# Hybrid SSM and gated-MLP block with adaptive norm, prompt and sample

A Trainium2 kernel in Tile, and a series of changes to it. Each change is traced through the code, then its result is given.

The kernel walks the 4096-row prompt in 8 blocks of 512 rows, and one block also carries the 32-row sample stream. Each block projects the normalised input held in `hT` as an fp16 high and low part, runs the convolution and state recurrence for 8 head pairs and the gated spatial mixing for 8 groups, and leaves 16 `mix` tiles. Those tiles are rescaled and split to fp16 by `finalize_mix` and `mix_split`, and `out_proj` multiplies them with `w_out`, normalises, adds the residual and stores to `st.y` while the next block is under way, or after the loop for the last block. Delayed stages sit in `pend` and are issued by `tick()` in order of due time and then of queueing. TensorE accumulates in 8 rotating PSUM slots, the other engines work on tagged SBUF slots, and semaphores derived from tile accesses order producers and consumers.

## The inputs

The reference program's inputs, by name, type and shape:

~~~text
x_prompt: float32 [1, 4096, 1024]
x_sample: float32 [1, 32, 1024]
state_conv: float32 [1, 1, 3, 1536]
state_ssm: float32 [1, 1, 16, 64, 128]
c_prompt: float32 [1, 1024]
c_sample: float32 [1, 1024]
w_ada: float32 [1, 1024, 3072]
b_ada: float32 [1, 3072]
g_pre: float32 [1, 1024]
g_post: float32 [1, 1024]
w_in: float32 [1, 1024, 5648]
conv_w: float32 [1, 4, 1536]
conv_b: float32 [1, 1536]
dt_bias: float32 [1, 16]
a_log: float32 [1, 16]
d_skip: float32 [1, 16]
g_v: float32 [1, 1024]
beta_v: float32 [1, 1024]
w_s: float32 [1, 8, 128, 128]
b_s: float32 [1, 8, 128]
w_out: float32 [1, 2048, 1024]
~~~

## The kernel

This version passes the check below.

~~~python
import math
from contextlib import ExitStack
import concourse.bass as bass
import concourse.tile as tile
from concourse import mybir
from concourse._compat import with_exitstack
from concourse.masks import make_identity
F32 = mybir.dt.float32
F16 = mybir.dt.float16
BF16 = mybir.dt.bfloat16
I32 = mybir.dt.int32
AF = mybir.ActivationFunctionType
ALU = mybir.AluOpType
AX = mybir.AxisListType
P = 128
DM = 1024
KT = DM // P
HD = 64
NH = 16
EPS = 1e-6
B23 = float(2 ** 23)
RSQRT_MAGIC = float(0x5F3759DF)
OFF_Z, OFF_X, OFF_B, OFF_C, OFF_DT = 0, 1024, 2048, 2304, 2560
OFF_U, OFF_V, OFF_G = 2576, 3600, 4624
R_SH, R_SC, R_GP, R_CW, R_CB, R_BV, R_GV, R_D, R_C = 0, 8, 16, 24, 72, 84, 92, 100, 108
R_N = 124
class Work:
    pass
class Stream:
    def __init__(self, name, idx, x, y, T, Q):
        self.name, self.idx, self.x, self.y, self.T, self.Q = name, idx, x, y, T, Q
        self.nch = T // Q
@with_exitstack
def hybrid_step_kernel(ctx: ExitStack, tc: tile.TileContext, io: dict, out: list):
    nc = tc.nc
    (y_p, y_s, conv_p, ssm_p, conv_s, ssm_s, v_s_out) = out
    x_p = io["x_prompt"][0]
    x_s = io["x_sample"][0]
    w_in = io["w_in"][0]
    w_out = io["w_out"][0]
    w_ada = io["w_ada"][0]
    SEQ = x_p.shape[0]
    T = 512
    NB = SEQ // T
    SB = min(3, NB - 1)
    TS = x_s.shape[0]
    const = ctx.enter_context(tc.tile_pool(name="const", bufs=1))
    wk = ctx.enter_context(tc.tile_pool(name="wk", bufs=1))
    psp = ctx.enter_context(tc.tile_pool(name="psp", bufs=8, space=bass.MemoryType.PSUM))
    dram = ctx.enter_context(tc.tile_pool(name="dram", bufs=1, space=bass.MemoryType.DRAM))
    def psum(name="ps"):
        return psp.tile([P, 512], F32, tag="ps", name=name)
    def big(name):
        return wk.tile([P, DM], F32, tag="big", name=name, bufs=7)
    def wslot(shape, dt, name):
        return wk.tile(shape, dt, tag="w", name=name, bufs=5)
    def tmp2(st, name):
        return wk.tile([P, st.T], F32, tag="t2" + st.name, name=name, bufs=4 if st is prompt else 2)
    def small(shape, name, dt=F32, bufs=2):
        return wk.tile(shape, dt, tag="sm_" + name, name=name, bufs=bufs)
    pend = []
    clk = [0, 0]
    def later(lag, fn, *args):
        if lag == 0:
            fn(*args)
            return
        clk[1] += 1
        pend.append((clk[0] + lag, clk[1], fn, args))
    def tick():
        clk[0] += 1
        while True:
            due = sorted((p for p in pend if p[0] <= clk[0]), key=lambda p: p[:2])
            if not due:
                return
            pend.remove(due[0])
            due[0][2](*due[0][3])
    def drain():
        while pend:
            tick()
    def newton(dst, t, yi, a):
        nc.vector.tensor_single_scalar(yi, t.bitcast(I32), 1, op=ALU.logical_shift_right)
        nc.vector.tensor_scalar(yi, yi, -1.0, RSQRT_MAGIC, op0=ALU.mult, op1=ALU.add)
        y = yi.bitcast(F32)
        for it in range(3):
            nc.vector.tensor_mul(a, y, y)
            nc.vector.tensor_mul(a, a, t)
            nc.vector.tensor_scalar(a, a, -0.5, 1.5, op0=ALU.mult, op1=ALU.add)
            nc.vector.tensor_mul(dst if it == 2 else y, y, a)
    def pow2_of_ssq(ss, shape, tag, s_out, inv_out=None):
        h = small(shape, tag + "_h", I32, bufs=1)
        nc.vector.tensor_scalar_max(h.bitcast(F32), ss, 2.0 ** -60)
        nc.vector.tensor_single_scalar(h, h, 24, op=ALU.logical_shift_right)
        nc.vector.tensor_scalar(s_out.bitcast(I32), h, -B23, 204.0 * B23, op0=ALU.mult, op1=ALU.add)
        if inv_out is not None:
            nc.vector.tensor_scalar(inv_out.bitcast(I32), h, B23, 50.0 * B23, op0=ALU.mult, op1=ALU.add)
    ident = const.tile([P, P], F32, name="ident")
    make_identity(nc, ident)
    identb = const.tile([P, P], BF16, name="identb")
    nc.vector.tensor_copy(identb, ident)
    ones = const.tile([P, P], F32, name="ones")
    nc.vector.memset(ones, 1.0)
    tri = const.tile([P, P], F32, name="tri")
    nc.gpsimd.affine_select(tri, ones, pattern=[[1, P]], compare_op=ALU.is_ge, fill=0.0,
                            base=0, channel_multiplier=-1)
    selc = const.tile([48, NH], BF16, name="selc")
    nc.vector.tensor_tensor(selc, ident[0:48, 0:16], ident[0:48, 16:32], op=ALU.add)
    nc.vector.tensor_tensor(selc, selc, ident[0:48, 32:48], op=ALU.add)
    rows = big("rows")[:, 0:P]
    nc.vector.memset(rows, 0.0)
    b_ada = io["b_ada"][0].rearrange("(r c) -> r c", c=P)
    ld = nc.sync.dma_start
    ld(out=rows[R_C:R_C + 8], in_=io["c_prompt"][0].rearrange("(r c) -> r c", c=P))
    ld(out=rows[R_C + 8:R_C + 16], in_=io["c_sample"][0].rearrange("(r c) -> r c", c=P))
    ld(out=rows[R_SH:R_SH + 16], in_=b_ada[0:16])
    ld(out=rows[R_GP:R_GP + 8], in_=io["g_pre"][0].rearrange("(r c) -> r c", c=P))
    ld(out=rows[R_CW:R_CW + 48], in_=io["conv_w"][0].rearrange("k (r c) -> (k r) c", c=P))
    ld(out=rows[R_CB:R_CB + 12], in_=io["conv_b"][0].rearrange("(r c) -> r c", c=P))
    ld(out=rows[R_BV:R_BV + 8], in_=io["beta_v"][0].rearrange("(r c) -> r c", c=P))
    ld(out=rows[R_GV:R_GV + 8], in_=io["g_v"][0].rearrange("(r c) -> r c", c=P))
    dsk = small([NH // 2, 2], "dsk", bufs=1)
    ld(out=dsk, in_=io["d_skip"][0].rearrange("(j h) -> j h", h=2))
    drow = small([NH // 2, P], "drow", bufs=1)
    nc.vector.tensor_copy(drow.rearrange("j (h p) -> j h p", h=2),
                          dsk.unsqueeze(2).to_broadcast([NH // 2, 2, HD]))
    ld(out=rows[R_D:R_D + 8], in_=drow)
    ps = psum("ps_rows")
    nc.tensor.transpose(ps[:, 0:P], rows, ident)
    cols = const.tile([P, P], F32, name="cols")
    nc.vector.tensor_copy(cols, ps[:, 0:P])
    dtb = const.tile([P, NH], F32, name="dtb")
    ld(out=dtb, in_=io["dt_bias"].to_broadcast([P, NH]))
    a_bc = const.tile([P, NH], F32, name="a_bc")
    ld(out=a_bc, in_=io["a_log"].to_broadcast([P, NH]))
    nc.scalar.activation(a_bc, a_bc, AF.Exp)
    nc.vector.tensor_scalar_mul(a_bc, a_bc, -1.0)
    sc_c = const.tile([P, KT, 2], F32, name="sc_c")
    nc.scalar.activation(sc_c.rearrange("p k s -> p s k"),
                         cols[:, R_C:R_C + 16].rearrange("p (s k) -> p s k", s=2), AF.Silu)
    prompt = Stream("p", 0, x_p, y_p[0], T, P)
    sample = Stream("s", 1, x_s, y_s[0], TS, TS)
    def load_x(st, r0, n, name):
        t = big(name)
        nc.sync.dma_start(out=t[0:n], in_=st.x[r0:r0 + n, :])
        return t
    def phase_a_load(st, t0):
        st.nxt = []
        ssq = small([P, st.nch], "ssq" + st.name)
        for c in range(st.nch):
            xt = load_x(st, t0 + c * st.Q, st.Q, "xa")
            junk = tmp2(prompt, "junk").bitcast(BF16)
            nc.scalar.activation(junk[0:st.Q], xt[0:st.Q], AF.Square, accum_out=ssq[0:st.Q, c:c + 1])
            st.nxt.append(xt)
        t = small([P, st.nch], "rs_t" + st.name)
        nc.vector.tensor_scalar(t[0:st.Q], ssq[0:st.Q], 1.0 / DM, EPS, op0=ALU.mult, op1=ALU.add)
        r = small([P, st.nch], "rs_r" + st.name)
        rs = r[0:st.Q]
        yi = small([P, st.nch], "rs_y" + st.name, I32)[0:st.Q]
        a = small([P, st.nch], "rs_a" + st.name)[0:st.Q]
        newton(rs, t[0:st.Q], yi, a)
        for c in range(st.nch):
            xt = st.nxt[c][0:st.Q]
            nc.vector.tensor_scalar(xt, xt, rs[:, c:c + 1], None, op0=ALU.mult)
    def phase_a_tail(st, lags=None):
        hT = wk.tile([P, 2, KT, st.T], F16, tag="hT" + st.name, name="hT" + st.name,
                     bufs=2 if st is prompt else 1)
        st.hN = hT
        for kt in range(KT):
            if lags is None:
                phase_a_kt(st, hT, st.nxt, kt)
            else:
                later(lags[kt], phase_a_kt, st, hT, st.nxt, kt)
    def phase_a_kt(st, hT, nxt, kt):
        Q, Ts = st.Q, st.T
        ps = psum("ps_xT")
        for c in range(st.nch):
            nc.tensor.transpose(ps[:, c * Q:(c + 1) * Q], nxt[c][0:Q, kt * P:(kt + 1) * P], ident[0:Q, 0:Q])
        full = tmp2(st, "full")
        nc.vector.tensor_scalar(full, ps[:, 0:Ts], gcol[:, st.idx, kt:kt + 1],
                                scol[:, st.idx, kt:kt + 1], op0=ALU.mult, op1=ALU.add)
        nc.scalar.activation(hT[:, 0, kt, :], full, AF.Copy)
        nc.gpsimd.tensor_tensor(hT[:, 1, kt, :], full, hT[:, 0, kt, :], op=ALU.subtract)
    phase_a_load(prompt, 0)
    def mod_cols(part, ps):
        for kt in range(KT):
            wa = wslot([P, DM], F32, "wa")
            nc.sync.dma_start(out=wa, in_=w_ada[kt * P:(kt + 1) * P, part * DM:(part + 1) * DM])
            for ct in range(KT):
                nc.tensor.matmul(ps[:, ct * 2:ct * 2 + 2], wa[:, ct * P:(ct + 1) * P], sc_c[:, kt, :],
                                 start=(kt == 0 and ct == 0), stop=(kt == KT - 1 and ct == KT - 1))
    gcol = const.tile([P, 2, KT], F32, name="gcol")
    scol = const.tile([P, 2, KT], F32, name="scol")
    for part, dst, row in ((0, scol, R_SH), (1, gcol, R_SC)):
        ps = psum("ps_mod")
        mod_cols(part, ps)
        nc.vector.tensor_tensor(dst, ps[:, 0:2 * KT].rearrange("p (c s) -> p s c", s=2),
                                cols[:, row:row + KT].unsqueeze(1).to_broadcast([P, 2, KT]), op=ALU.add)
    nc.vector.scalar_tensor_tensor(gcol, gcol, 1.0,
                                   cols[:, R_GP:R_GP + KT].unsqueeze(1).to_broadcast([P, 2, KT]),
                                   op0=ALU.add, op1=ALU.mult)
    bnd = const.tile([P, 2, KT], F32, name="bnd")
    bnd2 = const.tile([P, 2, KT], F32, name="bnd2")
    nc.vector.tensor_scalar(bnd, gcol, math.sqrt(DM), None, op0=ALU.mult)
    nc.vector.tensor_single_scalar(bnd.bitcast(I32), bnd.bitcast(I32), 0x7FFFFFFF, op=ALU.bitwise_and)
    nc.vector.tensor_single_scalar(bnd2.bitcast(I32), scol.bitcast(I32), 0x7FFFFFFF, op=ALU.bitwise_and)
    nc.vector.tensor_tensor(bnd, bnd, bnd2, op=ALU.add)
    bmx = const.tile([P, 1], F32, name="bmx")
    nc.vector.tensor_reduce(bmx, bnd, axis=AX.XY, op=ALU.max)
    ps = psum("ps_bmx")
    nc.tensor.transpose(ps[0:1, 0:P], bmx, ident)
    bm1 = const.tile([1, 1], F32, name="bm1")
    nc.vector.tensor_reduce(bm1, ps[0:1, 0:P], axis=AX.X, op=ALU.max)
    nc.vector.tensor_scalar_max(bm1, bm1, 2.0 ** -40)
    ps = psum("ps_bm1")
    nc.tensor.matmul(ps[:, 0:1], ones[0:1, :], bm1, start=True, stop=True)
    e_i = const.tile([P, 1], I32, name="e_i")
    nc.vector.tensor_copy(e_i.bitcast(F32), ps[:, 0:1])
    nc.vector.tensor_single_scalar(e_i, e_i, 23, op=ALU.logical_shift_right)
    a_sc = const.tile([P, 1], F32, name="a_sc")
    a_inv = const.tile([P, 1], F32, name="a_inv")
    nc.vector.tensor_scalar(a_sc.bitcast(I32), e_i, -B23, (127.0 + 14 + 127) * B23, op0=ALU.mult, op1=ALU.add)
    nc.vector.tensor_scalar(a_inv.bitcast(I32), e_i, B23, -14.0 * B23, op0=ALU.mult, op1=ALU.add)
    nc.vector.tensor_scalar(gcol, gcol, a_sc, None, op0=ALU.mult)
    nc.vector.tensor_scalar(scol, scol, a_sc, None, op0=ALU.mult)
    phase_a_tail(prompt)
    NS = 36
    scw = const.tile([P, NS], F32, name="scw")
    T_B, T_C, T_X, T_Z, T_U, T_G = 0, 2, 4, 12, 20, 28
    offs = ([OFF_B + i * P for i in range(2)] + [OFF_C + i * P for i in range(2)] +
            [OFF_X + i * P for i in range(8)] + [OFF_Z + i * P for i in range(8)] +
            [OFF_U + i * P for i in range(8)] + [OFF_G + i * P for i in range(8)])
    w_dram = [dram.tile([P, 2 * KT * P], F16, name=f"wd{j}", tag=f"wd{j}") for j in range(NS)]
    v_dram = [dram.tile([P, 2048], F16, name=f"vd{j}", tag=f"vd{j}") for j in range(8)]
    o_dram = [dram.tile([P, 2048], F16, name=f"od{j}", tag=f"od{j}") for j in range(16)]
    w_in_v = w_in.rearrange("(kt p) n -> p kt n", p=P)
    def ssq_total(cols_ap, n, tag):
        ps = psum("ps_ssq")
        for i in range(n):
            nc.tensor.matmul(ps[:, 0:1], ones, cols_ap[:, i:i + 1], start=(i == 0), stop=(i == n - 1))
        return ps[:, 0:1]
    def split_w(dst_hi, dst_lo, wf, s):
        nc.scalar.activation(dst_hi, wf, AF.Identity, scale=s)
        nc.vector.scalar_tensor_tensor(dst_lo, wf, s, dst_hi, op0=ALU.mult, op1=ALU.subtract)
    def wtile(j, first):
        wt = wslot([P, 2, KT, P], F16, "wt")
        if not first:
            nc.sync.dma_start(out=wt.rearrange("p a k c -> p (a k c)"), in_=w_dram[j])
            return wt
        wf = wslot([P, KT, P], F32, "wf")
        nc.sync.dma_start(out=wf, in_=w_in_v[:, :, offs[j]:offs[j] + P])
        ss = small([P, 1], "wss")
        nc.scalar.activation(wt[:, 0].bitcast(BF16), wf, AF.Square, accum_out=ss)
        s = small([P, 1], "wsc")
        pow2_of_ssq(ssq_total(ss, 1, "w"), [P, 1], "wp", s, scw[:, j:j + 1])
        nc.vector.tensor_scalar(scw[:, j:j + 1], scw[:, j:j + 1], a_inv, None, op0=ALU.mult)
        split_w(wt[:, 0], wt[:, 1], wf, s)
        nc.gpsimd.dma_start(out=w_dram[j], in_=wt.rearrange("p a k c -> p (a k c)"))
        return wt
    wdt = const.tile([P, KT, 2 * NH], F16, name="wdt")
    sc_dt = const.tile([P, 1], F32, name="sc_dt")
    wdf = big("wdf")[:, 0:KT * NH].rearrange("p (k h) -> p k h", h=NH)
    nc.sync.dma_start(out=wdf, in_=w_in_v[:, :, OFF_DT:OFF_DT + NH])
    ss = small([P, 1], "wss")
    wdj = tmp2(prompt, "junk").bitcast(BF16)[:, 0:KT * NH]
    nc.scalar.activation(wdj, wdf.rearrange("p k h -> p (k h)"), AF.Square, accum_out=ss)
    s = small([P, 1], "wsc")
    pow2_of_ssq(ssq_total(ss, 1, "d"), [P, 1], "wp", s, sc_dt)
    nc.vector.tensor_scalar(sc_dt, sc_dt, a_inv, None, op0=ALU.mult)
    split_w(wdt[:, :, 0:NH], wdt[:, :, NH:2 * NH], wdf, s)
    def global_scale(src, n, name):
        ss = const.tile([P, n], F32, name=name + "_ss")
        for i in range(n):
            wf = wslot([P, DM], F32, "wf")
            nc.sync.dma_start(out=wf, in_=src(i))
            junk = tmp2(prompt, "junk").bitcast(BF16)
            nc.scalar.activation(junk, wf, AF.Square, accum_out=ss[:, i:i + 1])
        s = const.tile([P, 1], F32, name=name + "_s")
        inv = const.tile([P, 1], F32, name=name + "_i")
        pow2_of_ssq(ssq_total(ss, n, name), [P, 1], "wp", s, inv)
        return s, inv
    def mtile(d, idx, src, s, first):
        wt = wslot([P, 2, 2, 512], F16, "wm")
        if not first:
            nc.sync.dma_start(out=wt.rearrange("p a k c -> p (a k c)"), in_=d[idx])
            return wt
        wf = wslot([P, 2, 512], F32, "wf")
        nc.sync.dma_start(out=wf, in_=src)
        split_w(wt[:, :, 0], wt[:, :, 1], wf, s)
        nc.gpsimd.dma_start(out=d[idx], in_=wt.rearrange("p a k c -> p (a k c)"))
        return wt
    def proj(j, active, first):
        wt = wtile(j, first)
        res = []
        for st in active:
            ps = psum("ps_proj")
            n = 0
            for kt in range(KT):
                for a, b in ((0, 0), (0, 1), (1, 0)):
                    nc.tensor.matmul(ps[:, 0:st.T], wt[:, a, kt, :], st.h[:, b, kt, :],
                                     start=(n == 0), stop=(n == 3 * KT - 1))
                    n += 1
            res.append(ps[:, 0:st.T])
        return res
    def conv(st, ps, ct, j, dst):
        Ts = st.T
        xp = wk.tile([P, Ts + 3], F32, tag="xp" + st.name, name="xp", bufs=2)
        nc.gpsimd.tensor_copy(xp[:, 0:3], st.halo[:, :, ct])
        nc.scalar.activation(xp[:, 3:Ts + 3], ps, AF.Identity, scale=scw[:, j:j + 1])
        nc.gpsimd.tensor_copy(st.halo[:, :, ct], xp[:, Ts:Ts + 3])
        def w(k):
            return cols[:, R_CW + k * 12 + ct:R_CW + k * 12 + ct + 1]
        nc.vector.tensor_scalar(dst, xp[:, 0:Ts], w(0), cols[:, R_CB + ct:R_CB + ct + 1],
                                op0=ALU.mult, op1=ALU.add)
        for k in range(1, 4):
            nc.vector.scalar_tensor_tensor(dst, xp[:, k:k + Ts], w(k), dst, op0=ALU.mult, op1=ALU.add)
        nc.scalar.activation(dst, dst, AF.Silu)
    def dt_stage(st):
        Q, n = st.Q, st.nch
        nm = st.name
        ps = psum("ps_dt")
        for c in range(n):
            for kt in range(KT):
                nc.tensor.matmul(ps[0:Q, c * 32:c * 32 + 32], st.h[:, 0, kt, c * Q:(c + 1) * Q], wdt[:, kt, :],
                                 start=(kt == 0), stop=False)
                nc.tensor.matmul(ps[0:Q, c * 32:c * 32 + NH], st.h[:, 1, kt, c * Q:(c + 1) * Q],
                                 wdt[:, kt, 0:NH], start=False, stop=(kt == KT - 1))
        pv = ps[0:Q, 0:n * 32].rearrange("q (c h) -> q c h", h=32)
        def t3(name, dt=F32, bufs=1):
            return small([P, n, NH], name + nm, dt, bufs)[0:Q]
        t = t3("dt_t")
        nc.vector.tensor_scalar(t, pv[:, :, 0:NH], sc_dt[0:Q], None, op0=ALU.mult)
        nc.vector.scalar_tensor_tensor(t, pv[:, :, NH:32], sc_dt[0:Q], t, op0=ALU.mult, op1=ALU.add)
        nc.vector.tensor_tensor(t, t, dtb[0:Q].unsqueeze(1).to_broadcast([Q, n, NH]), op=ALU.add)
        e, z, z2, p = t3("dt_e"), t3("dt_z"), t3("dt_z2"), t3("dt_p")
        nc.vector.scalar_tensor_tensor(e, t, -1.0, t, op0=ALU.mult, op1=ALU.min)
        nc.scalar.activation(e, e, AF.Exp)
        nc.vector.tensor_scalar(z, e, 2.0, None, op0=ALU.add)
        nc.vector.reciprocal(z, z)
        nc.vector.tensor_mul(z, z, e)
        nc.vector.tensor_mul(z2, z, z)
        nc.vector.tensor_scalar(p, z2, 1.0 / 17, None, op0=ALU.mult)
        for k in (15, 13, 11, 9, 7, 5, 3):
            nc.vector.scalar_tensor_tensor(p, p, 1.0 / k, z2, op0=ALU.add, op1=ALU.mult)
        nc.vector.scalar_tensor_tensor(p, p, 1.0, z, op0=ALU.add, op1=ALU.mult)
        nc.vector.tensor_scalar_max(t, t, 0.0)
        st.dt = t3("dt", bufs=2)
        nc.vector.scalar_tensor_tensor(st.dt, p, 2.0, t, op0=ALU.mult, op1=ALU.add)
        nc.vector.tensor_tensor(e, st.dt, a_bc[0:Q].unsqueeze(1).to_broadcast([Q, n, NH]), op=ALU.mult)
        later(2, dt_cumsum, st, e, z)
    def dt_cumsum(st, e, z):
        Q, n, nm = st.Q, st.nch, st.name
        def t3(name, dt=F32, bufs=1):
            return small([P, n, NH], name + nm, dt, bufs)[0:Q]
        ps = psum("ps_ac")
        ev = e.rearrange("q c h -> q (c h)")
        nc.tensor.matmul(ps[0:Q, 0:n * NH], tri[0:Q, 0:Q], ev, start=True, stop=True)
        nc.tensor.matmul(ps[:, 256:256 + n * NH], ones[0:Q, :], ev, start=True, stop=True)
        st.ac = t3("ac", bufs=2)
        nc.vector.tensor_copy(st.ac.rearrange("q c h -> q (c h)"), ps[0:Q, 0:n * NH])
        st.dc = small([P, n, NH], "dc" + nm)
        nc.scalar.activation(st.dc.rearrange("q c h -> q (c h)"), ps[:, 256:256 + n * NH], AF.Exp)
        st.de = t3("de", bufs=2)
        nc.vector.tensor_tensor(st.de, ps[0:Q, 256:256 + n * NH].rearrange("q (c h) -> q c h", h=NH),
                                st.ac, op=ALU.subtract)
        nc.scalar.activation(st.de, st.de, AF.Exp)
        a3 = small([P, n, 48], "a3" + nm, BF16, 1)[0:Q]
        nc.vector.tensor_copy(a3[:, :, 0:16], st.ac)
        nc.vector.tensor_tensor(z, st.ac, a3[:, :, 0:16], op=ALU.subtract)
        nc.vector.tensor_copy(a3[:, :, 16:32], z)
        nc.vector.tensor_tensor(a3[:, :, 32:48], z, a3[:, :, 16:32], op=ALU.subtract)
        later(1, dt_rows, st, a3)
    def dt_rows(st, a3):
        Q, n, nm = st.Q, st.nch, st.name
        ps = psum("ps_a3").bitcast(BF16)
        for c in range(n):
            nc.tensor.transpose(ps[0:48, c * Q:(c + 1) * Q], a3[:, c, :], identb[0:Q, 0:Q])
        st.acT = small([48, st.T], "acT" + nm, BF16)
        nc.vector.tensor_copy(st.acT, ps[0:48, 0:st.T])
    def b_stage(st, g, ps):
        if g == 0:
            st.cT, st.cb, st.bt, st.bT = [], [], [], []
        bT = wk.tile([P, st.T], F32, tag="bT" + st.name, name="bT", bufs=1)
        conv(st, ps, 8 + g, T_B + g, bT)
        st.bT.append(bT)
    def c_stage(st, g, ps):
        cT = wk.tile([P, st.T], F32, tag="cT" + st.name, name="cT", bufs=2)
        conv(st, ps, 10 + g, T_C + g, cT)
        st.cT.append(cT)
        later(1, bc_stage, st, g)
    def bc_stage(st, g):
        Q, n, Ts, nm = st.Q, st.nch, st.T, st.name
        bT, cT = st.bT[g], st.cT[g]
        ps = psum("ps_bt")
        for c in range(n):
            nc.tensor.transpose(ps[0:Q, c * P:(c + 1) * P], bT[:, c * Q:(c + 1) * Q], ident)
        bt = wk.tile([P, n, P], F32, tag="bt" + nm, name="bt", bufs=2)
        nc.scalar.activation(bt[0:Q].rearrange("q c m -> q (c m)"), ps[0:Q, 0:n * P], AF.Copy)
        st.bt.append(bt)
        ps = psum("ps_cb")
        for c in range(n):
            sl = slice(c * Q, (c + 1) * Q)
            nc.tensor.matmul(ps[0:Q, sl], bT[:, sl], cT[:, sl], start=True, stop=True)
        cb = wk.tile([P, n, Q], F32, tag="cb" + nm, name="cb", bufs=2)
        nc.vector.tensor_tensor(cb[0:Q], ps[0:Q, 0:Ts].rearrange("q (c l) -> q c l", l=Q),
                                tri[0:Q, 0:Q].unsqueeze(1).to_broadcast([Q, n, Q]), op=ALU.mult)
        st.cb.append(cb)
    def v_stage(active, first):
        ps = {}
        for st in active:
            st.v = [big("v") for _ in range(st.nch)]
        for half in range(2):
            for st in active:
                ps[st] = [psum("ps_v") for _ in range(st.nch)]
            for k2 in range(KT // 2):
                src = w_in_v[:, 2 * k2:2 * k2 + 2, OFF_V + half * 512:OFF_V + half * 512 + 512]
                wt = mtile(v_dram, half * 4 + k2, src, s_v, first)
                for kk in range(2):
                    kt = 2 * k2 + kk
                    for st in active:
                        for i, (a, b) in enumerate(((0, 0), (0, 1), (1, 0))):
                            for c in range(st.nch):
                                nc.tensor.matmul(ps[st][c][0:st.Q], st.h[:, a, kt, c * st.Q:(c + 1) * st.Q],
                                                 wt[:, kk, b, :], start=(kt == 0 and i == 0),
                                                 stop=(kt == KT - 1 and i == 2))
                if k2 < KT // 2 - 1:
                    tick()
            for st in active:
                for c in range(st.nch):
                    nc.scalar.activation(st.v[c][0:st.Q, half * 512:half * 512 + 512], ps[st][c][0:st.Q],
                                         AF.Identity, scale=sc_v[0:st.Q])
            tick()
        for st in active:
            Q, n = st.Q, st.nch
            mv = small([P, n, 2], "mv" + st.name)
            for c in range(n):
                bn = small([P, 2, 6], "bn" + st.name)
                for half in range(2):
                    nc.vector.bn_stats(bn[0:Q, half, :], st.v[c][0:Q, half * 512:half * 512 + 512])
                nc.vector.bn_aggr(mv[0:Q, c, :], bn[0:Q])
            t = small([P, n], "vt" + st.name)[0:Q]
            r = small([P, n], "vr" + st.name)[0:Q]
            yi = small([P, n], "vy" + st.name, I32)[0:Q]
            a = small([P, n], "va" + st.name)[0:Q]
            nc.vector.tensor_scalar(t, mv[0:Q, :, 1], EPS, None, op0=ALU.add)
            newton(r, t, yi, a)
            for c in range(n):
                nc.vector.tensor_scalar(st.v[c][0:Q], st.v[c][0:Q], mv[0:Q, c, 0:1], r[:, c:c + 1],
                                        op0=ALU.subtract, op1=ALU.mult)
    def new_mix(st):
        return wk.tile([P, st.T], F32, tag="mix" + st.name, name="mix", bufs=18 if st is prompt else 16)
    def add_mix(st, k, m):
        if not st.mix:
            st.acc = wk.tile([P, st.T], F32, tag="acc" + st.name, name="acc", bufs=1)
            nc.gpsimd.tensor_tensor(st.acc, m, m, op=ALU.mult)
        else:
            sq = tmp2(st, "sq")
            nc.gpsimd.tensor_tensor(sq, m, m, op=ALU.mult)
            nc.gpsimd.tensor_tensor(st.acc, st.acc, sq, op=ALU.add)
        st.mix[k] = m
    def pair_x(st, j, ps_x):
        w = Work()
        w.xsT = wk.tile([P, st.T], F32, tag="xsT" + st.name, name="xsT", bufs=2)
        conv(st, ps_x, j, T_X + j, w.xsT)
        w.m = new_mix(st)
        nc.vector.tensor_scalar(w.m, w.xsT, cols[:, R_D + j:R_D + j + 1], None, op0=ALU.mult)
        later(2, pair_xt, st, j, w)
        return w
    def pair_z(st, j, ps_z, w):
        w.zs = wk.tile([P, st.T], F32, tag="zs" + st.name, name="zs", bufs=3 if st is prompt else 3)
        nc.scalar.activation(w.zs, ps_z, AF.Silu, scale=scw[:, T_Z + j:T_Z + j + 1])
    def pair_xt(st, j, w):
        Q, n, Ts, nm = st.Q, st.nch, st.T, st.name
        g = j // 4
        ps = psum("ps_xt")
        for c in range(n):
            nc.tensor.transpose(ps[0:Q, c * P:(c + 1) * P], w.xsT[:, c * Q:(c + 1) * Q], ident)
        w.xdt = wk.tile([P, n, P], F32, tag="xdt" + nm, name="xdt", bufs=2)[0:Q]
        w.xde = wk.tile([P, n, P], F32, tag="xde" + nm, name="xde", bufs=1)[0:Q]
        hs = slice(2 * j, 2 * j + 2)
        for dst, src, f, eng in ((w.xdt, ps[0:Q, 0:n * P].rearrange("q (c m) -> q c m", c=n), st.dt, nc.vector),
                                 (w.xde, w.xdt, st.de, nc.gpsimd)):
            eng.tensor_tensor(dst.rearrange("q c (h p) -> q c h p", h=2),
                              src.rearrange("q c (h p) -> q c h p", h=2),
                              f[:, :, hs].unsqueeze(3).to_broadcast([Q, n, 2, HD]), op=ALU.mult)
        w.L = []
        w.E = tmp2(st, "E")
        for hh in range(2):
            h = 2 * j + hh
            ps_b = psum("ps_b")
            nc.tensor.matmul(ps_b[:, 0:Ts], selc[:, h:h + 1].to_broadcast([48, P]), st.acT, start=True, stop=True)
            L = wk.tile([P, n, Q], F32, tag="L" + nm, name="L", bufs=3)[0:Q]
            for c in range(n):
                nc.vector.tensor_scalar(L[:, c, :], ps_b[0:Q, c * Q:(c + 1) * Q], st.ac[:, c, h:h + 1], 0.0,
                                        op0=ALU.subtract, op1=ALU.min)
            nc.scalar.activation(L, L, AF.Exp)
            nc.scalar.activation(w.E[hh * HD:(hh + 1) * HD], ps_b[hh * HD:(hh + 1) * HD, 0:Ts], AF.Exp)
            nc.gpsimd.tensor_tensor(L, L, st.cb[g][0:Q], op=ALU.mult)
            w.L.append(L)
        later(1, pair_state, st, j, w)
    def pair_state(st, j, w):
        n, nm = st.nch, st.name
        g, hs = j // 4, slice(2 * j, 2 * j + 2)
        ps_s = psum("ps_s")
        for c in range(n):
            nc.tensor.matmul(ps_s[:, c * P:(c + 1) * P], st.bt[g][0:st.Q, c, :], w.xde[:, c, :],
                             start=True, stop=True)
        H = st.H[:, j * P:(j + 1) * P]
        w.hc = wk.tile([P, n, P], F32, tag="hc" + nm, name="hc", bufs=1)
        nc.vector.tensor_copy(w.hc[:, 0, :], H)
        for c in range(n):
            nh = w.hc[:, c + 1, :] if c < n - 1 else H
            nc.gpsimd.tensor_tensor(nh.rearrange("m (h p) -> m h p", h=2),
                                    w.hc[:, c, :].rearrange("m (h p) -> m h p", h=2),
                                    st.dc[:, c, hs].unsqueeze(2).to_broadcast([P, 2, HD]), op=ALU.mult)
            nc.vector.tensor_tensor(nh, nh, ps_s[:, c * P:(c + 1) * P], op=ALU.add)
        later(1, pair_y, st, j, w)
    def pair_y(st, j, w):
        Q, n, Ts = st.Q, st.nch, st.T
        g = j // 4
        ps_y = psum("ps_y")
        for hh in range(2):
            for c in range(n):
                nc.tensor.matmul(ps_y[hh * HD:(hh + 1) * HD, c * Q:(c + 1) * Q],
                                 w.xdt[:, c, hh * HD:(hh + 1) * HD], w.L[hh][:, c, :], start=True, stop=True)
        ps_o = psum("ps_o")
        for c in range(n):
            nc.tensor.matmul(ps_o[:, c * Q:(c + 1) * Q], w.hc[:, c, :], st.cT[g][:, c * Q:(c + 1) * Q],
                             start=True, stop=True)
        m = w.m
        nc.vector.tensor_tensor(m, ps_y[:, 0:Ts], m, op=ALU.add)
        nc.vector.tensor_tensor(w.E, ps_o[:, 0:Ts], w.E, op=ALU.mult)
        nc.gpsimd.tensor_tensor(m, m, w.E, op=ALU.add)
        nc.gpsimd.tensor_tensor(m, m, w.zs, op=ALU.mult)
        add_mix(st, j, m)
    def group_g(st, g, ps_g):
        m = new_mix(st)
        nc.scalar.activation(m, ps_g, AF.Silu, scale=scw[:, T_G + g:T_G + g + 1])
        return m
    def group_u(st, g, ps_u, m):
        Q, n, Ts, nm = st.Q, st.nch, st.T, st.name
        nc.vector.scalar_tensor_tensor(m, ps_u, scw[:, T_U + g:T_U + g + 1], m, op0=ALU.mult, op1=ALU.mult)
        ps = psum("ps_sp")
        for c in range(n):
            nc.tensor.matmul(ps[:, c * Q:(c + 1) * Q], st.v[c][0:Q, g * P:(g + 1) * P], wsT[0:Q, g, 0:Q],
                             start=True, stop=True)
        mx = tmp2(st, "mx")
        nc.vector.scalar_tensor_tensor(mx.rearrange("p (c t) -> p c t", c=n),
                                       ps[:, 0:Ts].rearrange("p (c t) -> p c t", c=n),
                                       cols[:, R_GV + g:R_GV + g + 1],
                                       r_sp[:, g, 0:Q].unsqueeze(1).to_broadcast([P, n, Q]),
                                       op0=ALU.mult, op1=ALU.add)
        nc.gpsimd.tensor_tensor(m, m, mx, op=ALU.mult)
        add_mix(st, 8 + g, m)
    def finalize_mix(st):
        Ts, nm, Q, n = st.T, st.name, st.Q, st.nch
        ps = psum("ps_ms")
        nc.tensor.matmul(ps[:, 0:Ts], ones, st.acc, start=True, stop=True)
        sb = tmp2(st, "sb")
        nc.vector.tensor_scalar_max(sb, ps[:, 0:Ts], 2.0 ** -60)
        sbi = sb.bitcast(I32)
        nc.vector.tensor_single_scalar(sbi, sbi, 24, op=ALU.logical_shift_right)
        nc.vector.tensor_scalar(sbi, sbi, -B23, 204.0 * B23, op0=ALU.mult, op1=ALU.add)
        later(2, mix_eps, st, sb)
        st.msplit = []
        for i in range(16):
            later(i // 4, mix_split, st, i, st.mix[i], sb)
    def mix_split(st, i, m, sb):
        t = tmp2(st, "ms")
        nc.vector.tensor_tensor(t, m, sb, op=ALU.mult)
        sp = m.bitcast(F16).rearrange("p (a t) -> p a t", a=2)
        nc.scalar.activation(sp[:, 0, :], t, AF.Copy)
        eng = nc.gpsimd if i % 2 else nc.vector
        eng.tensor_tensor(sp[:, 1, :], t, sp[:, 0, :], op=ALU.subtract)
        st.msplit.append(sp)
    def mix_eps(st, sb):
        Q, n, nm = st.Q, st.nch, st.name
        ps = psum("ps_c")
        for c in range(n):
            nc.tensor.matmul(ps[0:Q, c:c + 1], sb[0:1, c * Q:(c + 1) * Q], ones[0:1, 0:1], start=True, stop=True)
        st.c2 = small([P, n], "c2" + nm)[0:Q]
        nc.vector.tensor_scalar(st.c2, ps[0:Q, 0:n], s_o[0:Q], None, op0=ALU.mult)
        nc.vector.tensor_mul(st.c2, st.c2, st.c2)
        nc.vector.tensor_scalar(st.c2, st.c2, EPS, None, op0=ALU.mult)
    def out_proj(active, first):
        for st in active:
            st.o = [big("o") for _ in range(st.nch)]
            st.os = small([P, st.nch, 2], "os" + st.name)
        ps = {}
        for half in range(2):
            for st in active:
                ps[st] = [psum("ps_out") for _ in range(st.nch)]
            for k2 in range(8):
                src = w_out.rearrange("(kt p) n -> p kt n", p=P)[:, 2 * k2:2 * k2 + 2, half * 512:half * 512 + 512]
                wt = mtile(o_dram, half * 8 + k2, src, s_o, first)
                for kk in range(2):
                    kt = 2 * k2 + kk
                    for st in active:
                        for i, (a, b) in enumerate(((0, 0), (0, 1), (1, 0))):
                            for c in range(st.nch):
                                nc.tensor.matmul(ps[st][c][0:st.Q], st.msplit[kt][:, a, c * st.Q:(c + 1) * st.Q],
                                                 wt[:, kk, b, :], start=(kt == 0 and i == 0),
                                                 stop=(kt == 15 and i == 2))
                if k2 < 7:
                    tick()
            for st in active:
                for c in range(st.nch):
                    osl = st.o[c][0:st.Q, half * 512:half * 512 + 512]
                    nc.scalar.activation(osl, ps[st][c][0:st.Q], AF.Square,
                                         accum_out=st.os[0:st.Q, c, half:half + 1])
                    nc.scalar.activation(osl, ps[st][c][0:st.Q], AF.Copy)
            tick()
        for st in active:
            Q, n, nm = st.Q, st.nch, st.name
            if st is sample:
                st.gp = big("gp_s")
                nc.sync.dma_start(out=st.gp[0:TS], in_=gp_dram[1:2, :].to_broadcast([TS, DM]))
            t = small([P, n], "ot" + nm)[0:Q]
            r = small([P, n], "or" + nm)[0:Q]
            yi = small([P, n], "oy" + nm, I32)[0:Q]
            a = small([P, n], "oa" + nm)[0:Q]
            nc.vector.tensor_tensor(t, st.os[0:Q, :, 0], st.os[0:Q, :, 1], op=ALU.add)
            nc.vector.scalar_tensor_tensor(t, t, 1.0 / DM, st.c2, op0=ALU.mult, op1=ALU.add)
            newton(r, t, yi, a)
            for c in range(n):
                o = st.o[c][0:Q]
                xr = load_x(st, st.t0o + c * Q, Q, "xr")
                nc.vector.scalar_tensor_tensor(o, o, r[:, c:c + 1], st.gp[0:Q], op0=ALU.mult, op1=ALU.mult)
                nc.gpsimd.tensor_tensor(o, o, xr[0:Q], op=ALU.add)
                nc.gpsimd.dma_start(out=st.y[st.t0o + c * Q:st.t0o + (c + 1) * Q, :], in_=o)
    def finish(st, conv_out, ssm_out):
        hk = small([P, 36], "hk")
        nc.vector.tensor_copy(hk, st.halo.rearrange("p k c -> p (k c)"))
        ps = psum("ps_f")
        nc.tensor.transpose(ps[0:36, 0:P], hk, ident)
        hr = small([36, P], "hr", bufs=1)
        nc.vector.tensor_copy(hr, ps[0:36, 0:P])
        nc.gpsimd.dma_start(out=conv_out.rearrange("k (c p) -> (k c) p", p=P), in_=hr)
        so = big("so")
        for hb in range(2):
            ps = psum("ps_f")
            for i in range(4):
                j = hb * 4 + i
                nc.tensor.transpose(ps[:, i * P:(i + 1) * P], st.H[:, j * P:(j + 1) * P], ident)
            nc.vector.tensor_copy(so[:, hb * 512:(hb + 1) * 512], ps)
        nc.gpsimd.dma_start(out=ssm_out.rearrange("(j h) p n -> (h p) j n", h=2),
                            in_=so.rearrange("q (j n) -> q j n", n=P))
    prompt.H = const.tile([P, DM], F32, name="Hp")
    nc.gpsimd.memset(prompt.H, 0.0)
    prompt.halo = const.tile([P, 3, 12], F32, name="halo_p")
    nc.gpsimd.memset(prompt.halo, 0.0)
    gp_dram = dram.tile([2, DM], F32, name="gp_dram")
    gp_p = const.tile([P, DM], F32, name="gp_p")
    wsT = const.tile([P, KT, P], F32, name="wsT")
    r_sp = const.tile([P, KT, P], F32, name="r_sp")
    def late_constants():
        gr = wslot([P, DM], F32, "gr")
        ba = wslot([P, DM], F32, "ba")
        gpo = wslot([P, DM], F32, "gpo")
        nc.sync.dma_start(out=ba[0:2], in_=io["b_ada"][:, 2 * DM:3 * DM].to_broadcast([2, DM]))
        nc.sync.dma_start(out=gpo[0:2], in_=io["g_post"].to_broadcast([2, DM]))
        pg = [psum("ps_gate") for _ in range(2)]
        for kt in range(KT):
            wa = wslot([P, DM], F32, "wa")
            nc.sync.dma_start(out=wa, in_=w_ada[kt * P:(kt + 1) * P, 2 * DM:3 * DM])
            for half in range(2):
                nc.tensor.matmul(pg[half][0:2], sc_c[:, kt, :], wa[:, half * 512:(half + 1) * 512],
                                 start=(kt == 0), stop=(kt == KT - 1))
        for half in range(2):
            hsl = slice(half * 512, (half + 1) * 512)
            nc.vector.tensor_tensor(gr[0:2, hsl], pg[half][0:2], ba[0:2, hsl], op=ALU.add)
        nc.vector.tensor_mul(gr[0:2], gr[0:2], gpo[0:2])
        nc.gpsimd.dma_start(out=gp_dram, in_=gr[0:2])
        nc.sync.dma_start(out=gp_p, in_=gp_dram[0:1, :].to_broadcast([P, DM]))
        prompt.gp = gp_p
        ws = wslot([P, KT, P], F32, "ws")
        nc.sync.dma_start(out=ws, in_=io["w_s"][0].rearrange("g t s -> t g s"))
        bs = wslot([P, DM], F32, "bs")
        nc.sync.dma_start(out=bs, in_=io["b_s"].rearrange("o g t -> o (g t)").to_broadcast([P, DM]))
        for g in range(KT):
            ps = psum("ps_ws")
            nc.tensor.transpose(ps[:, 0:P], ws[:, g, :], ident)
            nc.vector.tensor_tensor(wsT[:, g, :], ps[:, 0:P], tri, op=ALU.mult)
            nc.tensor.matmul(ps[:, P:2 * P], ones, wsT[:, g, :], start=True, stop=True)
            nc.vector.scalar_tensor_tensor(r_sp[:, g, :], ps[:, P:2 * P], cols[:, R_BV + g:R_BV + g + 1],
                                           bs[:, g * P:(g + 1) * P], op0=ALU.mult, op1=ALU.add)
    def start_sample():
        st = sample
        phase_a_load(st, 0)
        phase_a_tail(st)
        st.halo = const.tile([P, 3, 12], F32, name="halo_s")
        hr = small([36, P], "hr", bufs=1)
        nc.sync.dma_start(out=hr, in_=io["state_conv"][0, 0].rearrange("k (c p) -> (k c) p", p=P))
        ps = psum("ps_h")
        nc.tensor.transpose(ps[:, 0:36], hr, ident[0:36, 0:36])
        nc.vector.tensor_copy(st.halo.rearrange("p k c -> p (k c)"), ps[:, 0:36])
        st.H = big("Hs")
        so = big("so")
        nc.sync.dma_start(out=so.rearrange("q (j n) -> q j n", n=P),
                          in_=io["state_ssm"][0, 0].rearrange("(j h) p n -> (h p) j n", h=2))
        for hb in range(2):
            ps = psum("ps_h")
            for i in range(4):
                j = hb * 4 + i
                nc.tensor.transpose(ps[:, i * P:(i + 1) * P], so[:, j * P:(j + 1) * P], ident)
            nc.vector.tensor_copy(st.H[:, hb * 512:(hb + 1) * 512], ps)
    def v_output():
        gv, bv = wslot([P, DM], F32, "gv"), wslot([P, DM], F32, "bv")
        nc.sync.dma_start(out=gv[0:TS], in_=io["g_v"].to_broadcast([TS, DM]))
        nc.sync.dma_start(out=bv[0:TS], in_=io["beta_v"].to_broadcast([TS, DM]))
        nc.vector.tensor_mul(gv[0:TS], gv[0:TS], sample.v[0][0:TS])
        nc.vector.tensor_tensor(gv[0:TS], gv[0:TS], bv[0:TS], op=ALU.add)
        nc.gpsimd.dma_start(out=v_s_out[0, 0], in_=gv[0:TS])
    s_v = sc_v = s_o = None
    prev = None
    if SB == 0:
        start_sample()
    for b in range(NB):
        first = b == 0
        active = [prompt]
        prompt.h = prompt.hN
        if b == SB:
            sample.h = sample.hN
            active.append(sample)
        if b + 1 < NB:
            phase_a_load(prompt, (b + 1) * T)
        for st in active:
            dt_stage(st)
        for g in range(2):
            for off, fn in ((T_B, b_stage), (T_C, c_stage)):
                res = proj(off + g, active, first)
                for si, st in enumerate(active):
                    fn(st, g, res[si])
                tick()
                if off + g == T_B and prev is not None:
                    for st in prev:
                        finalize_mix(st)
        if b + 1 < NB:
            phase_a_tail(prompt, [1 + k for k in range(KT)])
        if prev is not None:
            out_proj(prev, b == 1)
        if first:
            s_v, inv = global_scale(lambda i: w_in[i * P:(i + 1) * P, OFF_V:OFF_V + DM], KT, "gv")
            sc_v = const.tile([P, 1], F32, name="sc_v")
            nc.vector.tensor_mul(sc_v, inv, a_inv)
        v_stage(active, first)
        if first:
            late_constants()
        if b == SB:
            v_output()
        for st in active:
            st.mix = {}
            st.t0o = b * T if st is prompt else 0
        for j in range(8):
            res = proj(T_X + j, active, first)
            ws = [pair_x(st, j, res[si]) for si, st in enumerate(active)]
            tick()
            res = proj(T_Z + j, active, first)
            for si, st in enumerate(active):
                pair_z(st, j, res[si], ws[si])
            tick()
        if first:
            s_o, _ = global_scale(lambda i: w_out[i * P:(i + 1) * P, :], 16, "go")
        if b + 1 == SB:
            later(6, start_sample)
        for g in range(KT):
            res = proj(T_G + g, active, first)
            ms = [group_g(st, g, res[si]) for si, st in enumerate(active)]
            tick()
            res = proj(T_U + g, active, first)
            for si, st in enumerate(active):
                group_u(st, g, res[si], ms[si])
            tick()
        if b == SB:
            finish(sample, conv_s[0, 0], ssm_s[0, 0])
        prev = active
    drain()
    for st in prev:
        finalize_mix(st)
    while len(prompt.msplit) < 16:
        tick()
    out_proj(prev, NB == 1)
    finish(prompt, conv_p[0, 0], ssm_p[0, 0])
_INS = ["x_prompt", "x_sample", "state_conv", "state_ssm", "c_prompt", "c_sample", "w_ada", "b_ada", "g_pre",
        "g_post", "w_in", "conv_w", "conv_b", "dt_bias", "a_log", "d_skip", "g_v", "beta_v", "w_s", "b_s", "w_out"]
def _outs(shapes):
    seq, dec = shapes["x_prompt"][1], shapes["x_sample"][1]
    return [(1, seq, DM), (1, dec, DM), (1, 1, 3, 1536), (1, 1, NH, HD, P), (1, 1, 3, 1536),
            (1, 1, NH, HD, P), (1, 1, dec, DM)]
def kernel(**inputs):
    import numpy as _np
    import concourse.bacc as _bacc
    from concourse.bass_utils import run_bass_kernel_spmd as _run
    nc = _bacc.Bacc("TRN2", target_bir_lowering=False, num_devices=1)
    arrays, io, outs = {}, {}, []
    for name in _INS:
        a = _np.ascontiguousarray(inputs[name])
        arrays[f"in_{name}_dram"] = a
        io[name] = nc.dram_tensor(f"in_{name}_dram", a.shape, mybir.dt.from_np(a.dtype), kind="ExternalInput").ap()
    shapes = _outs({k: inputs[k].shape for k in _INS})
    for i, shape in enumerate(shapes):
        outs.append(nc.dram_tensor(f"out_{i}_dram", shape, F32, kind="ExternalOutput").ap())
    with tile.TileContext(nc) as tc:
        hybrid_step_kernel(tc, io, outs)
    r = _run(nc, [arrays], core_ids=[0])
    return tuple(r.results[0][f"out_{i}_dram"] for i in range(len(shapes)))
~~~

## The check

Each version is built for the chip and then run in the instruction-level simulator with its race detector on. The run must end, and the outputs must be finite and agree with the reference within bounds. A version can fail by a data race (a PSUM bank conflict among them), a semaphore race, a deadlock, NaN or inf, wrong values, a read of memory that it has not written, or a refusal by the build. The simulator fills memory that was never written with NaN and refuses most reads of bytes that still belong to an earlier tile. Tile gives a tile its slot at its first write; tiles of one tag take their slots in the order in which the code first writes them, while other ready work may be reordered; a deadlock over slots is found when the kernel is built.

## Change 1, to the kernel above

~~~diff
--- before.py
+++ after.py
@@ -498,7 +498,7 @@
         later(1, pair_state, st, j, w)
     def pair_state(st, j, w):
         n, nm = st.nch, st.name
-        g, hs = j // 4, slice(2 * j, 2 * j + 2)
+        g = j // 4
         ps_s = psum("ps_s")
         for c in range(n):
             nc.tensor.matmul(ps_s[:, c * P:(c + 1) * P], st.bt[g][0:st.Q, c, :], w.xde[:, c, :],
@@ -508,10 +508,12 @@
         nc.vector.tensor_copy(w.hc[:, 0, :], H)
         for c in range(n):
             nh = w.hc[:, c + 1, :] if c < n - 1 else H
-            nc.gpsimd.tensor_tensor(nh.rearrange("m (h p) -> m h p", h=2),
-                                    w.hc[:, c, :].rearrange("m (h p) -> m h p", h=2),
-                                    st.dc[:, c, hs].unsqueeze(2).to_broadcast([P, 2, HD]), op=ALU.mult)
-            nc.vector.tensor_tensor(nh, nh, ps_s[:, c * P:(c + 1) * P], op=ALU.add)
+            for hh in range(2):
+                hsl = slice(hh * HD, (hh + 1) * HD)
+                nc.vector.scalar_tensor_tensor(nh[:, hsl], w.hc[:, c, hsl],
+                                               st.dc[:, c, 2 * j + hh:2 * j + hh + 1],
+                                               ps_s[:, c * P + hh * HD:c * P + (hh + 1) * HD],
+                                               op0=ALU.mult, op1=ALU.add)
         later(1, pair_y, st, j, w)
     def pair_y(st, j, w):
         Q, n, Ts = st.Q, st.nch, st.T
~~~

The change replaces the GpSimd multiply and Vector add of the state recurrence in `pair_state` with one Vector `scalar_tensor_tensor` per chunk and head. Two things are to be checked: whether each head's `st.dc` column, `hsl` half and `ps_s` columns belong together, and whether `w.hc[:, 0, :]` holds the old `H` before the last chunk overwrites it, including when `n` is 1.

`pair_xt` fills `w.xde` in the order `"q c (h p) -> q c h p"`, so head `hh` owns 64 of the 128 columns of a chunk, starting at `hh * HD`. The matmul into `ps_s[:, c * P:(c + 1) * P]` keeps that order. The new instruction joins `hsl` of `nh` and `w.hc`, the 64 columns of `ps_s` from `c * P + hh * HD`, and the `st.dc` column `2 * j + hh`, which is entry `hh` of the former `hs`. It computes old state times decay plus `ps_s`. Only `ps_s` lies in PSUM; the Trainium skill's page "PSUM — Partial Sum Buffer" allows a VectorE instruction one tensor input from there.

`nc.vector.tensor_copy(w.hc[:, 0, :], H)` precedes the loop. With `n` 4, chunks 0 to 2 write `w.hc` entries 1 to 3, and chunk 3 reads entry 3 and writes `H`. With `n` 1 the only chunk reads entry 0 and writes `H`. The write to `H` conflicts with the copy's read, so the tracked dependency orders them. `pair_y` then finds all `n` entries of `w.hc` filled.

Verdict: it passes the check.

Result: the version passed the check.

## Change 2, to the kernel above

~~~diff
--- before.py
+++ after.py
@@ -61,9 +61,6 @@
     pend = []
     clk = [0, 0]
     def later(lag, fn, *args):
-        if lag == 0:
-            fn(*args)
-            return
         clk[1] += 1
         pend.append((clk[0] + lag, clk[1], fn, args))
     def tick():
~~~

The change removes the branch of `later` that called a function at once for lag 0, so such calls are queued until the next `tick()`. Two things are to be checked: whether all 16 entries of each `st.msplit` are appended in index order before `out_proj` reads them, and whether `sb` keeps its slot until the last `mix_split` and `mix_eps` have read it.

Only `later(i // 4, mix_split, st, i, st.mix[i], sb)` ever passes lag 0, for `i` 0 to 3. Let `finalize_mix` run at clock t, just after the first B tick. `tick()` sorts due entries by due time and then by queueing number. The next C tick takes splits 0 to 3 (due t) and then 4 to 7 (due t+1). The second B tick takes `mix_eps` and 8 to 11, and the second C tick takes 12 to 15. `out_proj` follows with 16 entries in index order. After the block loop, `while len(prompt.msplit) < 16:` spends three ticks the same way.

`sb` and the `ms` tiles share one `tmp2` tag, with 4 slots for the prompt and 2 for the sample. A tile's release depends on all its accessors, so `sb` keeps its slot through the sixteenth split and `mix_eps`. Each `ms` is consumed inside its own `mix_split`, so one further slot is enough. `dt_cumsum`, `dt_rows` and `bc_stage`, which run in the same ticks, use other tags, and `phase_a_kt` is queued only after the four projections. The first writes of the tag stay `sb`, then `ms` 0 to 15.

Verdict: it passes the check.

Result: the version passed the check.

## Change 3, to the kernel above

~~~diff
--- before.py
+++ after.py
@@ -450,10 +450,10 @@
     def add_mix(st, k, m):
         if not st.mix:
             st.acc = wk.tile([P, st.T], F32, tag="acc" + st.name, name="acc", bufs=1)
-            nc.gpsimd.tensor_tensor(st.acc, m, m, op=ALU.mult)
+            nc.scalar.activation(st.acc, m, AF.Square)
         else:
             sq = tmp2(st, "sq")
-            nc.gpsimd.tensor_tensor(sq, m, m, op=ALU.mult)
+            nc.scalar.activation(sq, m, AF.Square)
             nc.gpsimd.tensor_tensor(st.acc, st.acc, sq, op=ALU.add)
         st.mix[k] = m
     def pair_x(st, j, ps_x):
~~~

The change computes the squares of `m` in `add_mix` with a Scalar engine `Square` activation in place of a GpSimd multiply. Two things are to be checked: whether each first write of `sq` gets a `tmp2` slot whose release does not depend on work behind that activation, and whether `Square` reads the finished fp32 `m` before `mix_split` overwrites it through its F16 view.

The sample's `tmp2` tag has 2 slots. When `pair_y` for pair j reaches `add_mix`, `E` of pair j+1 may already hold one, since that `pair_xt` was queued earlier for the same tick. The other slot is `E` of pair j, last read by `nc.gpsimd.tensor_tensor(m, m, w.E, op=ALU.add)`. `Square` reads `m` after the later multiply by `w.zs`, so by its own data it already follows that read. In `group_u` the slot that `sq` may have to wait for is that of `mx`, last read by the multiply that produces `m`. Everything the slot waits for is ahead of the activation, and the add into `st.acc` frees `sq` again. The prompt has 4 slots under the same order.

`Square` depends on the last GpSimd write of `m`, so it sees the finished fp32 tile. Its result enters `st.acc`, then the `ps_ms` matmul, then `sb`. `mix_split` computes `t` from `sb` and writes the F16 view from `t`, so that overwrite follows the square by data flow. The Trainium skill's page "ScalarE: Activation LUTs" lists square at a budget of 1 ULP, far inside 2e-2.

Verdict: it passes the check.

Result: the version passed the check.

## Change 4, to the kernel above

~~~diff
--- before.py
+++ after.py
@@ -447,7 +447,7 @@
                                         op0=ALU.subtract, op1=ALU.mult)
     def new_mix(st):
         return wk.tile([P, st.T], F32, tag="mix" + st.name, name="mix", bufs=18 if st is prompt else 16)
-    def add_mix(st, k, m):
+    def add_mix(st, m):
         if not st.mix:
             st.acc = wk.tile([P, st.T], F32, tag="acc" + st.name, name="acc", bufs=1)
             nc.gpsimd.tensor_tensor(st.acc, m, m, op=ALU.mult)
@@ -455,7 +455,7 @@
             sq = tmp2(st, "sq")
             nc.gpsimd.tensor_tensor(sq, m, m, op=ALU.mult)
             nc.gpsimd.tensor_tensor(st.acc, st.acc, sq, op=ALU.add)
-        st.mix[k] = m
+        st.mix.append(m)
     def pair_x(st, j, ps_x):
         w = Work()
         w.xsT = wk.tile([P, st.T], F32, tag="xsT" + st.name, name="xsT", bufs=2)
@@ -530,7 +530,7 @@
         nc.vector.tensor_tensor(w.E, ps_o[:, 0:Ts], w.E, op=ALU.mult)
         nc.gpsimd.tensor_tensor(m, m, w.E, op=ALU.add)
         nc.gpsimd.tensor_tensor(m, m, w.zs, op=ALU.mult)
-        add_mix(st, j, m)
+        add_mix(st, m)
     def group_g(st, g, ps_g):
         m = new_mix(st)
         nc.scalar.activation(m, ps_g, AF.Silu, scale=scw[:, T_G + g:T_G + g + 1])
@@ -549,7 +549,7 @@
                                        r_sp[:, g, 0:Q].unsqueeze(1).to_broadcast([P, n, Q]),
                                        op0=ALU.mult, op1=ALU.add)
         nc.gpsimd.tensor_tensor(m, m, mx, op=ALU.mult)
-        add_mix(st, 8 + g, m)
+        add_mix(st, m)
     def finalize_mix(st):
         Ts, nm, Q, n = st.T, st.name, st.Q, st.nch
         ps = psum("ps_ms")
@@ -561,8 +561,8 @@
         nc.vector.tensor_scalar(sbi, sbi, -B23, 204.0 * B23, op0=ALU.mult, op1=ALU.add)
         later(2, mix_eps, st, sb)
         st.msplit = []
-        for i in range(16):
-            later(i // 4, mix_split, st, i, st.mix[i], sb)
+        for i, m in enumerate(st.mix):
+            later(i // 4, mix_split, st, i, m, sb)
     def mix_split(st, i, m, sb):
         t = tmp2(st, "ms")
         nc.vector.tensor_tensor(t, m, sb, op=ALU.mult)
@@ -747,7 +747,7 @@
         if b == SB:
             v_output()
         for st in active:
-            st.mix = {}
+            st.mix = []
             st.t0o = b * T if st is prompt else 0
         for j in range(8):
             res = proj(T_X + j, active, first)
~~~

The change turns `st.mix` from a dictionary keyed by tile index into a list that `add_mix` appends to. Two things are to be checked: whether the delayed `pair_y` calls and the direct `group_u` calls append in the row order of `w_out` that `out_proj` assumes for `st.msplit`, and whether the list holds all 16 tiles when `finalize_mix` enumerates it.

Let `pair_x` for pair 7 run at clock c. Its `later(2, pair_xt, st, j, w)` runs at the tick after the Z projection, c+2, where `pair_y` for pair 6 also appends. `pair_state` for pair 7 is due at c+3, the tick after `group_g` for group 0, and `pair_y` is due at c+4. `group_u` for group 0 is called directly before that tick and appends first. So position 7 of the list holds group 0 and position 8 holds pair 7, in every block and for both streams. `out_proj` multiplies `st.msplit[kt]` by rows `kt * 128` onward of `w_out`, where row block 7 belongs to pair 7 and row block 8 to group 0. Two of the 16 products use each other's weights.

The length is right: `pair_y` for pair 7 appends at the first U tick, group 7 appends before the last one, and `finalize_mix` comes in the next block or after the loop, so it enumerates 16. The sum in `st.acc` does not depend on order, so `sb` and `st.c2` stay correct. All values are finite, but both `y` outputs are wrong.

Verdict: it gives wrong values.

Result: the version gave wrong values.

~~~text
output 0 (1, 4096, 1024): relative error 2.323e-01 (under 2e-2 is asked for); farthest at (0, 1505, 625): -1.410988688468933 for 3.462059497833252
output 1 (1, 32, 1024): relative error 2.347e-01 (under 2e-2 is asked for); farthest at (0, 16, 901): -1.1384843587875366 for 1.9202407598495483
output 2 (1, 1, 3, 1536): relative error 4.129e-07 (under 2e-2 is asked for); farthest at (0, 0, 2, 520): 1.8563710451126099 for 1.8563729524612427
output 3 (1, 1, 16, 64, 128): relative error 5.030e-06 (under 2e-2 is asked for); farthest at (0, 0, 14, 6, 118): 0.35910582542419434 for 0.35911160707473755
output 4 (1, 1, 3, 1536): relative error 5.882e-07 (under 2e-2 is asked for); farthest at (0, 0, 1, 1052): 2.7220771312713623 for 2.722073793411255
[cut]
~~~

## Change 5, on top of change 1

~~~diff
--- before.py
+++ after.py
@@ -1,3 +1,4 @@
+import itertools
 import math
 from contextlib import ExitStack
 import concourse.bass as bass
@@ -142,7 +143,7 @@
         t = big(name)
         nc.sync.dma_start(out=t[0:n], in_=st.x[r0:r0 + n, :])
         return t
-    def phase_a_load(st, t0):
+    def phase_a_load(st, t0, lag=0, then=None):
         st.nxt = []
         ssq = small([P, st.nch], "ssq" + st.name)
         for c in range(st.nch):
@@ -150,6 +151,8 @@
             junk = tmp2(prompt, "junk").bitcast(BF16)
             nc.scalar.activation(junk[0:st.Q], xt[0:st.Q], AF.Square, accum_out=ssq[0:st.Q, c:c + 1])
             st.nxt.append(xt)
+        later(lag, phase_a_norm, st, ssq, then)
+    def phase_a_norm(st, ssq, then):
         t = small([P, st.nch], "rs_t" + st.name)
         nc.vector.tensor_scalar(t[0:st.Q], ssq[0:st.Q], 1.0 / DM, EPS, op0=ALU.mult, op1=ALU.add)
         r = small([P, st.nch], "rs_r" + st.name)
@@ -160,6 +163,8 @@
         for c in range(st.nch):
             xt = st.nxt[c][0:st.Q]
             nc.vector.tensor_scalar(xt, xt, rs[:, c:c + 1], None, op0=ALU.mult)
+        if then is not None:
+            then()
     def phase_a_tail(st, lags=None):
         hT = wk.tile([P, 2, KT, st.T], F16, tag="hT" + st.name, name="hT" + st.name,
                      bufs=2 if st is prompt else 1)
@@ -303,9 +308,9 @@
     def conv(st, ps, ct, j, dst):
         Ts = st.T
         xp = wk.tile([P, Ts + 3], F32, tag="xp" + st.name, name="xp", bufs=2)
-        nc.gpsimd.tensor_copy(xp[:, 0:3], st.halo[:, :, ct])
+        nc.vector.tensor_copy(xp[:, 0:3], st.halo[:, :, ct])
         nc.scalar.activation(xp[:, 3:Ts + 3], ps, AF.Identity, scale=scw[:, j:j + 1])
-        nc.gpsimd.tensor_copy(st.halo[:, :, ct], xp[:, Ts:Ts + 3])
+        nc.vector.tensor_copy(st.halo[:, :, ct], xp[:, Ts:Ts + 3])
         def w(k):
             return cols[:, R_CW + k * 12 + ct:R_CW + k * 12 + ct + 1]
         nc.vector.tensor_scalar(dst, xp[:, 0:Ts], w(0), cols[:, R_CB + ct:R_CB + ct + 1],
@@ -450,10 +455,10 @@
     def add_mix(st, k, m):
         if not st.mix:
             st.acc = wk.tile([P, st.T], F32, tag="acc" + st.name, name="acc", bufs=1)
-            nc.gpsimd.tensor_tensor(st.acc, m, m, op=ALU.mult)
+            nc.scalar.activation(st.acc, m, AF.Square)
         else:
             sq = tmp2(st, "sq")
-            nc.gpsimd.tensor_tensor(sq, m, m, op=ALU.mult)
+            nc.scalar.activation(sq, m, AF.Square)
             nc.gpsimd.tensor_tensor(st.acc, st.acc, sq, op=ALU.add)
         st.mix[k] = m
     def pair_x(st, j, ps_x):
@@ -564,7 +569,7 @@
         later(2, mix_eps, st, sb)
         st.msplit = []
         for i in range(16):
-            later(i // 4, mix_split, st, i, st.mix[i], sb)
+            later(i // 2, mix_split, st, i, st.mix[i], sb)
     def mix_split(st, i, m, sb):
         t = tmp2(st, "ms")
         nc.vector.tensor_tensor(t, m, sb, op=ALU.mult)
@@ -602,14 +607,15 @@
                                                  wt[:, kk, b, :], start=(kt == 0 and i == 0),
                                                  stop=(kt == 15 and i == 2))
                 if k2 < 7:
-                    tick()
+                    yield
             for st in active:
                 for c in range(st.nch):
                     osl = st.o[c][0:st.Q, half * 512:half * 512 + 512]
                     nc.scalar.activation(osl, ps[st][c][0:st.Q], AF.Square,
                                          accum_out=st.os[0:st.Q, c, half:half + 1])
                     nc.scalar.activation(osl, ps[st][c][0:st.Q], AF.Copy)
-            tick()
+            if half == 0:
+                yield
         for st in active:
             Q, n, nm = st.Q, st.nch, st.name
             if st is sample:
@@ -628,6 +634,7 @@
                 nc.vector.scalar_tensor_tensor(o, o, r[:, c:c + 1], st.gp[0:Q], op0=ALU.mult, op1=ALU.mult)
                 nc.gpsimd.tensor_tensor(o, o, xr[0:Q], op=ALU.add)
                 nc.gpsimd.dma_start(out=st.y[st.t0o + c * Q:st.t0o + (c + 1) * Q, :], in_=o)
+        yield
     def finish(st, conv_out, ssm_out):
         hk = small([P, 36], "hk")
         nc.vector.tensor_copy(hk, st.halo.rearrange("p k c -> p (k c)"))
@@ -723,22 +730,25 @@
             sample.h = sample.hN
             active.append(sample)
         if b + 1 < NB:
-            phase_a_load(prompt, (b + 1) * T)
+            phase_a_load(prompt, (b + 1) * T, 7 if b else 3, lambda: phase_a_tail(prompt, [1 + k for k in range(KT)]))
         for st in active:
             dt_stage(st)
-        for g in range(2):
-            for off, fn in ((T_B, b_stage), (T_C, c_stage)):
-                res = proj(off + g, active, first)
-                for si, st in enumerate(active):
-                    fn(st, g, res[si])
+        outs = out_proj(prev, b == 1) if prev is not None else iter(())
+        def out_steps(n):
+            for _ in itertools.islice(outs, n):
                 tick()
-                if off + g == T_B and prev is not None:
-                    for st in prev:
-                        finalize_mix(st)
-        if b + 1 < NB:
-            phase_a_tail(prompt, [1 + k for k in range(KT)])
-        if prev is not None:
-            out_proj(prev, b == 1)
+        for i, (off, g, fn) in enumerate(((T_B, 0, b_stage), (T_C, 0, c_stage),
+                                          (T_B, 1, b_stage), (T_C, 1, c_stage))):
+            res = proj(off + g, active, first)
+            for si, st in enumerate(active):
+                fn(st, g, res[si])
+            tick()
+            if i == 0 and prev is not None:
+                for st in prev:
+                    finalize_mix(st)
+            if i in (1, 2):
+                out_steps(2)
+        out_steps(16)
         if first:
             s_v, inv = global_scale(lambda i: w_in[i * P:(i + 1) * P, OFF_V:OFF_V + DM], KT, "gv")
             sc_v = const.tile([P, 1], F32, name="sc_v")
~~~

The change makes `out_proj` a generator interleaved with the B and C projections, delays `phase_a_norm` and the mix splits, and moves some GpSimd work to Vector and Scalar. Two things are to be checked: whether every `out_proj` call, the one after the block loop included, is iterated to its end, and whether `big` slots for `st.o` come free while `phase_a_kt` still needs `st.nxt`.

`out_proj` now yields 7 times per half, once between the halves and once after its stores, 16 times in all. In the block loop `out_steps(2)` takes 2 steps twice, and `out_steps(16)` takes the other 12 and runs the generator to its end. That covers `b` from 1 to 7, hence blocks 0 to 6 of the prompt and the sample of block 3. After the loop stands the bare statement `out_proj(prev, NB == 1)`, which only builds a generator. Its stores for block 7, rows 3584 to 4095, are never issued.

`big` has 7 slots. At the first write of `st.o`, for `b` from 1 to 6, the 4 `st.nxt` tiles still await `phase_a_kt` 4 to 7, so 3 slots are free, or 2 at `b` 3, where `Hs` holds another. At `b` 3, 2 of 4 `st.o` tiles wait; with the sample in `prev`, 2 of 5 do. They hold 2 PSUM slots, the second half takes at most 5, and at least 1 of 8 is left for `ps_xT`. Those transposes read no `st.o`, so they finish and free the slots.

The last 512 rows of `y_p` therefore remain unwritten memory, which the simulator fills with NaN.

Verdict: it produces NaN or inf.

Result: the version produced NaN or inf.

~~~text
output 0 (1, 4096, 1024): relative error nan (under 2e-2 is asked for); farthest at (0, 3584, 0): nan for -0.8853750824928284; 524288 of 4194304 elements are not finite
output 1 (1, 32, 1024): relative error 5.817e-07 (under 2e-2 is asked for); farthest at (0, 15, 865): -2.973806142807007 for -2.9738006591796875
output 2 (1, 1, 3, 1536): relative error 4.129e-07 (under 2e-2 is asked for); farthest at (0, 0, 2, 520): 1.8563710451126099 for 1.8563729524612427
output 3 (1, 1, 16, 64, 128): relative error 5.030e-06 (under 2e-2 is asked for); farthest at (0, 0, 14, 6, 118): 0.35910582542419434 for 0.35911160707473755
output 4 (1, 1, 3, 1536): relative error 5.882e-07 (under 2e-2 is asked for); farthest at (0, 0, 1, 1052): 2.7220771312713623 for 2.722073793411255
[cut]
~~~
